# A change to a kernel

A Trainium2 kernel in raw Bass. Each change is traced through the code before it is run; then its result is given, and at the end why.

## The inputs

From the reference program:

~~~python
D_MODEL = 1024
BATCH = 1
SEQ = 512
DEPTH = 2
DEC_BATCH = 8
DEC_SEQ = 4
PAST_LEN = 1024
PAGE_SIZE = 128
N_META = 16
N_MIXERS = 2
N_MLA_LAYERS = (DEPTH + 1) // 2
N_LRU_LAYERS = DEPTH // 2
N_HEADS = 16
Q_LORA = 384
KV_LORA = 256
QK_NOPE = 64
QK_ROPE = 32
V_HEAD = 64
ROPE_THETA = 10000.0
ATTN_SCALE = (QK_NOPE + QK_ROPE) ** -0.5
Q_BLOCK = 128
LRU_WIDTH = D_MODEL
LRU_BLOCKS = 8
LRU_BLOCK = LRU_WIDTH // LRU_BLOCKS
CONV_W = 4
LRU_C = 8.0
D_FF = ((8 * D_MODEL + 3 * 256 - 1) // (3 * 256)) * 256
ALPHA = (2 * DEPTH) ** 0.25
BETA = (8 * DEPTH) ** -0.25
NORM_EPS = 1e-5
kernel_name = 'hybrid_mla_rglru_decoder_step'
~~~

The reference program's inputs, by name, type and shape:

~~~text
x_prompt: float32 [1, 512, 1024]
x_sample: float32 [8, 4, 1024]
cache_latent: float32 [1, 80, 128, 256]
cache_krope: float32 [1, 80, 128, 32]
page_table: int32 [8, 8]
state_lru_h: float32 [1, 8, 1024]
state_conv: float32 [1, 8, 3, 1024]
meta_tokens: float32 [16, 1024]
mla_w_in: float32 [1, 1024, 672]
mla_q_norm: float32 [1, 384]
mla_w_q_up: float32 [1, 384, 1536]
mla_kv_norm: float32 [1, 256]
mla_w_uk: float32 [1, 256, 16, 64]
mla_w_uv: float32 [1, 256, 16, 64]
mla_w_o: float32 [1, 1024, 1024]
lru_w_in: float32 [1, 1024, 2048]
lru_conv_w: float32 [1, 4, 1024]
lru_conv_b: float32 [1, 1024]
lru_w_a: float32 [1, 8, 128, 128]
lru_b_a: float32 [1, 1024]
lru_w_i: float32 [1, 8, 128, 128]
lru_b_i: float32 [1, 1024]
lru_lambda: float32 [1, 1024]
lru_w_o: float32 [1, 1024, 1024]
ffn_w_gu: float32 [2, 1024, 5632]
ffn_w_down: float32 [2, 2816, 1024]
ln_g: float32 [2, 2, 1024]
ln_b: float32 [2, 2, 1024]
~~~

## The kernel

This version passes the check below. Parts that the changes do not touch are left out, as marked.

~~~python
from contextlib import ExitStack
import numpy as np
import concourse.bass as bass
from concourse import mybir
F32 = mybir.dt.float32
F32R = mybir.dt.float32r
BF16 = mybir.dt.bfloat16
I32 = mybir.dt.int32
ALU = mybir.AluOpType
ACT = mybir.ActivationFunctionType
AX = mybir.AxisListType
P = 128
D = 1024
KD = D // P
SEQ, META = 512, 16
NP = SEQ + META
B, TS = 8, 4
NS = B * TS
T = NP + NS
TH = T // 2
HEADS, NOPE, ROPE, VH = 16, 64, 32, 64
QL_R, KV_R = 384, 256
KQ, KC = QL_R // P, KV_R // P
# ... lines 24 to 32 left out
EPS = 1e-5
# ... lines 34 to 36 left out
PR_AT = (0, 128, 384, 768, 1280, 1808)
XR = T // 5
# ... lines 39 to 41 left out
V_CB, V_BA, V_BI, V_LAM, V_QN, V_KN = 96, 104, 112, 120, 128, 131
NV = 133
# ... lines 44 to 51 left out
W_D = KD * 2 * P
# ... lines 53 to 76 left out
def trunk(nc, x_prompt, x_sample, cache_latent, cache_krope, page_table, state_lru_h, state_conv, meta_tokens,
# ... lines 78 to 83 left out
    with ExitStack() as ctx:
# ... lines 85 to 91 left out
        def area(at, end):
            pos = [at]
            def put(name, shape, dt=F32):
                t, pos[0] = place(name, shape, dt, pos[0])
                assert pos[0] <= end, (name, pos[0], end)
                return t
            put.at = lambda: pos[0]
            return put
        xT = sb("xT", [P, KD, T])
        xh = sb("xh", [P, KD, T], F32R)
        xl = sb("xl", [P, KD, T], F32R)
        raw = [sb(f"raw{s}", [P, W_MAX]) for s in range(2)]
        ident = sb("ident", [P, P])
# ... lines 105 to 108 left out
        vec = sb("vec", [P, NV])
# ... lines 110 to 112 left out
        stT = sb("stT", [P, KD, 32])
        stat = sb("stat", [P, 2, T])
        ring_at = top[0]
        wh = [sb(f"wh{s}", [P, W_MAX], F32R) for s in range(2)]
        wl = [sb(f"wl{s}", [P, W_MAX], F32R) for s in range(2)]
        ring_end = top[0]
        reg = top[0]
        LIMIT = nc.sbuf_top
        put = area(reg, LIMIT)
        z = put("z", [P, KQ + KC, T])
        krs = put("krs", [P, T])
        trig = put("trig", [P, T])
        pages = put("pages", [1, B * PAGES], I32)
        wuv = put("wuv", [P, KC, HEADS * VH])
        wq = [put(f"wq{s}", [P, KQ, P]) for s in range(2)]
        wuk = put("wuk", [P, KC, P])
# ... lines 129 to 136 stand in the diff
        late_at = reg + 50000
        qlat = put("qlat", [P, KC, B, HEADS, TS])
        qrot = put("qrot", [P, B, HEADS, TS])
        wukT = [put(f"wukT{s}", [NOPE, KV_R]) for s in range(2)]
        mx = put("mx", [P, 2])
        rsum = put("rsum", [P, 4])
        Ctok = [put(f"Ctok{s}", [P, PAGES, KV_R + 2 * ROPE]) for s in range(2)]
        Ctok.append(area(heads_at, LIMIT)("Ctok2", [P, PAGES, KV_R + 2 * ROPE]))
        OL = put("OL", [P, KC, HEADS, B, TS])
        put = area(LIMIT - 28672, LIMIT)
        xin = put("xin", [XR, 5, D])
        prow = put("prow", [P, 2, P])
# ... lines 149 to 156 stand in the diff
        PT = put("PT", [P, 4, NP])
        PT4 = put("PT4", [META, META])
        put = area(ring_at, ring_at + 4 * W_MAX)
        CT = put("CT", [P, KC, PAST])
        qs = [put(f"qs{s}", [P, KC, ROWS]) for s in range(3)]
        qrs = [put(f"qrs{s}", [P, ROWS]) for s in range(3)]
        PTn = put("PTn", [NS, ROWS])
        put = area(ring_at + 8 * W_MAX, ring_at + 12 * W_MAX)
        CTR = put("CTR", [P, PAST])
        Ps = put("Ps", [P, PAST + NS])
        PTs = put("PTs", [P, PAGES, ROWS])
        put = area(reg, LIMIT)
# ... lines 169 to 175 left out
        put = area(reg, LIMIT)
# ... lines 177 to 192 left out
        put = area(LIMIT - 4160, LIMIT)
        hrow = put("hrow", [36, D])
        put = area(reg, LIMIT)
        yrow = [put(f"yrow{s}", [P, D]) for s in range(2)]
        ps = ctx.enter_context(nc.psum_tensor("ps", [P, 8 * 512], F32))
        def pair(j, lo=0, hi=P):
            return ps[lo:hi, 1024 * j:1024 * j + 1024].rearrange("p (h c) -> p h c", h=2)[:, :, 0:TH]
        def halves(ap):
            return ap.rearrange("p (h c) -> p h c", h=2)
        def samples_of(t):
            return t[:, UP:UL].rearrange("p (b s) -> p b s", b=B)[:, :, 0:TS]
        def sem(name):
            return ctx.enter_context(nc.semaphore(name))
        raw_in = [sem("raw_in0"), sem("raw_in1")]
        hi_ok, lo_ok = sem("hi_ok"), sem("lo_ok")
        t0_ok, t1_ok = sem("t0_ok"), sem("t1_ok")
        f0_ok, f1_ok = sem("f0_ok"), sem("f1_ok")
# ... lines 210 to 216 stand in the diff
            "z_sq", "z_ms", "z_eps", "z_root", "z_inv", "z_ok", "kr_step", "k_rope"))
        s_lt, s_lte, s_lout = sem("lat_turned"), sem("lat_read"), [sem(f"lat_out{s}") for s in range(3)]
        s_v, s_ve, s_vd = sem("v_sum"), sem("v_act"), sem("v_dve")
        wq_in, wuk_in = [sem("wq_in0"), sem("wq_in1")], sem("wuk_in")
        wq_sw, v_cp, q_sum, q_act, q_dve, q_rot = (sem(n) for n in ("wq_sw", "v_cp", "q_sum", "q_act", "q_dve", "q_rot"))
        k_sum, k_act, k_dve = sem("k_sum"), sem("k_act"), sem("k_dve")
        wt_sum, wt_rd, ql_sum, ql_rd = (sem(n) for n in ("wt_sum", "wt_rd", "ql_sum", "ql_rd"))
        sc_sum, sc_max, sc_exp, sc_inv, sc_nrm, pt_sum, pt_rd = (sem(n) for n in (
            "sc_sum", "sc_max", "sc_exp", "sc_inv", "sc_nrm", "pt_sum", "pt_rd"))
        o_sum, o_hi, o_lo = sem("o_sum"), sem("o_hi"), sem("o_lo")
        pg_in = [sem(f"pg_in{s}") for s in range(3)]
        d_q, d_fill, d_fa, d_fd, d_s, d_max, d_exp, d_inv, d_nrm = (sem(n) for n in (
            "d_q", "d_fill", "d_fa", "d_fd", "d_s", "d_max", "d_exp", "d_inv", "d_nrm"))
        d_pt, d_pa, d_pd, d_o, d_oa, d_od, d_v, d_vh, d_vl = (sem(n) for n in (
            "d_pt", "d_pa", "d_pd", "d_o", "d_oa", "d_od", "d_v", "d_vh", "d_vl"))
        n_acc, n_mean, n_dev, n_sq, n_var, n_eps, n_root, n_inv = (sem(n) for n in (
            "n_acc", "n_mean", "n_dev", "n_sq", "n_var", "n_eps", "n_root", "n_inv"))
        n_ssq, n_rest, n_rcp, n_rsq, n_ctr, n_ctrp = (sem(n) for n in ("n_ssq", "n_rest", "n_rcp", "n_rsq", "n_ctr", "n_ctrp"))
        n_t, n_hi, n_lo, n_x = (sem(n) for n in ("n_t", "n_hi", "n_lo", "n_x"))
        m_h, m_l = sem("m_h"), sem("m_l")
        r_pad, r_x0, r_cv, r_xh, r_xl, r_g, r_ge, r_ix, r_a, r_th, r_a2, r_v, r_sq = (
            sem("r_" + n) for n in "pad x0 cv xh xl g ge ix a th a2 v sq".split())
        r_u, r_sm, r_s, r_s2, r_y, r_yh, r_yl, r_hc, r_hh, r_z, r_t, r_te = (
            sem("r_" + n) for n in "u sm s s2 y yh yl hc hh z t te".split())
        r_out = sem("r_out")
        y_t, y_a, y_d, y_out = sem("y_t"), sem("y_a"), sem("y_d"), [sem("y_out0"), sem("y_out1")]
# ... lines 243 to 245 left out
        FFN = [(C_FF0, 0), (C_FF1, 1)]
        @block.sync
        def _(sp):
            def slot_free(c):
                if above_zero(c - 1):
                    sp.wait_ge(lo_ok, c - 1)
            def load(w, cols, c, u):
                slot_free(c)
                K_, W_ = w
# ... lines 255 to 270 stand in the diff
                sp.dma_start(prow[r:r + n, 0, :], a).then_inc(in_par, 16)
            for a, r, n in ((lru_conv_b, V_CB, 8), (lru_b_a, V_BA, 8), (lru_b_i, V_BI, 8), (lru_lambda, V_LAM, 8),
                            (mla_q_norm, V_QN, KQ), (mla_kv_norm, V_KN, KC)):
                sp.dma_start(prow[r - 96:r - 96 + n, 1, :],
                             a[0].rearrange("(k p) -> k p", p=P)).then_inc(in_par, 16)
            sp.dma_start(srow[0:24, :], state_conv[0].rearrange("b j d -> (b j) d")).then_inc(in_st, 16)
            sp.dma_start(srow[24:32, :], state_lru_h[0]).then_inc(in_st, 16)
            sp.dma_start(cst[:, 0:P], c_mask).then_inc(in_cst, 16)
            sp.dma_start(cst[:, P:P + B * NS], c_smask).then_inc(in_cst, 16)
            sp.dma_start(trig[:], c_trig).then_inc(in_att, 16)
            sp.dma_start(wuv[:], mla_w_uv[0].rearrange("(k p) h v -> p k (h v)", p=P)).then_inc(in_att, 16)
# ... lines 282 to 284 left out
            for d0, s0, n in ((0, 512, 160), (160, 656, 16), (176, 640, 16), (192, 0, 64)):
                sp.dma_start(last[:, :, d0:d0 + n], win[:, :, s0:s0 + n]).then_inc(raw_in[0], 16)
# ... lines 287 to 295 left out
            def sample_pages(b, u, used=None):
# ... lines 297 to 300 left out
                for n, page in enumerate(numbers):
                    sp.dma_start(Ctok[u][:, n:n + 1, 0:KV_R],
                                 cache_latent[0, bass.ds(page, 1)].rearrange("a p c -> p a c")).then_inc(pg_in[u], 16)
                    sp.dma_start(Ctok[u][:, n, KV_R:KV_R + 2 * ROPE].rearrange("p (a c) -> p a c", a=2),
                                 cache_krope[0, bass.ds(page, 1)].rearrange("a p c -> p a c").broadcast_to(
                                     [P, 2, ROPE])).then_inc(pg_in[u], 16)
            sp.wait_ge(s_xt, KD)
            sp.wait_ge(s_pt_, 2)
            sp.wait_ge(s_stt, 1)
            sp.wait_ge(s_cb, 3)
            sp.wait_ge(s_par, 26)
# ... lines 312 to 332 left out
            def load_gu(layer, half, c, j, q, u):
# ... lines 334 to 337 left out
                for k0, k1 in ((0, 4), (4, 8)):
                    sp.dma_start(view[:, k0:k1, 0:P], gu[:, k0:k1, bass.ds(col, P)]).then_inc(raw_in[u], 16)
                    sp.dma_start(view[:, k0:k1, P:2 * P], gu[:, k0:k1, bass.ds(col + FF, P)]).then_inc(raw_in[u], 16)
            def ffn(base, layer):
                for half in range(2):
                    b0 = base + 15 * half
# ... lines 344 to 362 left out
            for t in range(5):
# ... lines 364 to 367 left out
                else:
                    sp.dma_start(y_sample.rearrange("b t d -> (b t) d"), yrow[0][0:NS, :]).then_inc(y_out[0], 16)
# ... lines 370 to 372 left out
        def _(pe):
            def dense(jp, u, K_, W_, col, rh, rl, done, first=None):
                hi = wh[u][:, 0:K_ * W_].rearrange("p (k n) -> p k n", k=K_)
                lo = wl[u][:, 0:K_ * W_].rearrange("p (k n) -> p k n", k=K_)
                for k in range(K_):
                    if first is not None:
                        first(k)
                    for n, (w, x) in enumerate(((hi, rh), (hi, rl), (lo, rh))):
                        for h in range(2):
                            mm = pe.matmul(ps[:, 1024 * jp + 512 * h:1024 * jp + 512 * h + TH], w[:, k, col:col + P],
# ... lines 383 to 395 stand in the diff
                            for h in range(2):
                                mm = pe.matmul(ps[:, 1024 * jp + 512 * h:1024 * jp + 512 * h + TH],
                                               w[:, k, jp * P:jp * P + P], x[:, k, h * TH:(h + 1) * TH],
                                               start=(k == 0 and i == 0), stop=(k == KD - 1 and i == 2))
                        if k == KD - 1:
                            mm.then_inc((t0_ok, done1)[jp], 1)
            def chunk(c, u, K_, W_, rh, rl, first=None):
                pe.wait_ge(lo_ok, c + 1)
                if above_zero(c):
                    pe.wait_ge(f0_ok, c)
                dense(0, u, K_, W_, 0, rh, rl, t0_ok, first)
                if above_zero(c):
                    pe.wait_ge(f1_ok, c)
                dense(1, u, K_, W_, P, rh, rl, t1_ok)
# ... lines 410 to 414 left out
            def last_chunks(c, us, K_, rh, rl, n):
                pe.wait_ge(lo_ok, c + 1)
                pe.wait_ge(f0_ok, c)
# ... lines 418 to 420 left out
                pe.wait_ge(f1_ok, c)
                dense(1, us[0], K_, 256, P, rh, rl, t1_ok)
                pe.wait_ge(lo_ok, c + 2)
                pe.wait_ge(f0_ok, c + 1)
                dense(0, us[1], K_, 256, 0, rh, rl, t0_ok)
                def beside(k):
                    if k == K_ - 2:
                        pe.wait_ge(n_acc, EARLY * (n + 1))
                        pe.wait_ge(f0_ok, c + 2)
# ... lines 430 to 433 left out
                pe.wait_ge(f1_ok, c + 1)
                dense(1, us[1], K_, 256, P, rh, rl, t1_ok, beside)
                pe.wait_ge(n_ssq, 5 * (n + 1))
                total(3072, 0, ssq, True, False)
                pe.wait_ge(n_sq, KD * n + 7)
                total(3072, 0, sq[0], False, False)
                pe.wait_ge(n_dev, KD * n + 8)
                total(0, 0, xT[:, 7, :], False, True).then_inc(n_rest, 1)
# ... lines 442 to 505 stand in the diff
                    pe.wait_ge(o_lo, (p - 1) * 2)
                for h in range(2):
                    for k in range(KC):
                        mm = pe.matmul(ps[:, 512 * (6 + h):512 * (6 + h) + NP // 2], wuk[:, k, :],
                                       z[:, KQ + k, h * (NP // 2):(h + 1) * (NP // 2)], start=(k == 0), stop=(k == KC - 1))
                mm.then_inc(k_sum, 1)
            def queries(h, u, n):
                if n == 0:
# ... lines 514 to 519 left out
            def scores(h, u, i):
                n = P if i < 4 else META
                bank = 512 * (2 + i % 2)
# ... lines 523 to 534 left out
            def turn(h, u, i):
# ... lines 536 to 539 left out
                bank = 512 * (4 + i % 2)
                for j in range(i + 1):
                    kk = P if j < 4 else META
                    m = P if j == 0 else n
                    at = PR_AT[i] + j * P
# ... lines 545 to 547 left out
            def outputs(h, u):
# ... lines 549 to 553 left out
                for j in range(5):
                    kk = P if j < 4 else META
                    for half in range(2):
# ... lines 557 to 560 left out
                        at = 512 * (6 + half) + q0 - half * hp
# ... lines 562 to 599 left out
            pe.wait_ge(s_lte, 6)
            for n in range(2):
                queries(0, 0, n)
            pe.wait_ge(s_ve, 5)
# ... lines 604 to 615 left out
            def fill(n, u, f):
                at = (0, 2, 4, 1, 3, 5).index(f)
# ... lines 618 to 620 left out
                bank = 512 * (4 + at % 2)
# ... lines 622 to 642 left out
            def sample_turn(b):
# ... lines 644 to 650 left out
                pe.transpose(ps[0:NS, 3584:3584 + ROWS], Ps[0:ROWS, PAST:PAST + NS], ident[0:ROWS, 0:ROWS]).then_inc(d_pt, 1)
            def sample_out(b, u):
# ... lines 653 to 656 left out
                for k in range(KC):
                    at = (1536, 3712)[k]
# ... lines 659 to 695 left out
            for h in range(HEADS):
                for k in range(KC):
                    mm = pe.matmul(ps[64 * (h % 2):64 * (h % 2) + VH, NS * (h // 2):NS * (h // 2 + 1)],
                                   wuv[:, k, VH * h:VH * (h + 1)], OL[:, k, h, :, :].rearrange("p b t -> p (b t)"),
                                   start=(k == 0), stop=(k == KC - 1))
            mm.then_inc(d_v, 1)
            pe.wait_ge(d_vl, 1)
            for c in (C_WO, C_WO + 1):
                chunk(c, c % 2, KD, 256, xh, xl)
            last_chunks(C_WO + 2, (C_WO % 2, 1 - C_WO % 2), KD, xh, xl, 0)
            def ffn(base, layer, n):
# ... lines 707 to 713 stand in the diff
                    body = lambda c, j, q, u: chunk(c, u, FH, 256, hh, hl)
                    if half == 0:
                        chunk_loop(pe, b0 + FH, 4, body, tail=0)
                    else:
                        c = b0 + FH
                        for j in range(2):
                            chunk(c + j, (c + j) % 2, FH, 256, hh, hl)
                        last_chunks(c + 2, (c % 2, 1 - c % 2), FH, hh, hl, n + 1)
# ... lines 722 to 728 stand in the diff
                    dense(0, u, KD, 256, 0, xh, xl, t0_ok)
                    pe.wait_ge(f1_ok, c)
                    dense(1, u, KD, 256, P, xh, xl, r_g)
                pe.wait_ge(r_xl, j + 1)
                pe.wait_ge(r_ge, j * 2)
                for g in range(2):
                    for n, (w, x) in enumerate(((wh[u], xch), (wh[u], xcl), (wl[u], xch))):
                        for h in range(2):
                            at = 1024 * (2 + g) + 512 * h
                            mm = pe.matmul(ps[:, at:at + TH], w[:, W_D + g * P:W_D + (g + 1) * P],
                                           x[:, h * TH:(h + 1) * TH], start=(n == 0), stop=(n == 2))
                mm.then_inc(t1_ok, 1)
# ... lines 741 to 753 left out
            for t in range(5):
                n = P if t < 4 else NS
                t0 = META + P * t
# ... lines 757 to 761 left out
                for k in range(KD):
                    at = 1024 * (t % 2) + k * P
                    mm = pe.transpose(ps[0:n, at:at + P], xT[:, k, t0:t0 + n], ident[:])
                mm.then_inc(y_t, 1)
        @block.scalar
        def _(act):
            def split(c, q, u, w):
                act.wait_ge(raw_in[u], q * 64 + 64)
                if above_zero(c - 1):
                    act.wait_ge(t1_ok, c - 1)
                act.activation(wh[u][:, 0:w], raw[u][:, 0:w], ACT.Copy).then_inc(hi_ok, 1)
            def split_next(c, q, u, w):
                if isinstance(c, int):
# ... lines 775 to 814 stand in the diff
                act.wait_ge(sc_max, h * 5 + (i + 1))
                act.activation(Pr[u][0:n, PR_AT[i]:PR_AT[i] + w], ps[0:n, 512 * (2 + i % 2):512 * (2 + i % 2) + w],
                               ACT.Exp, bias=mx[0:n, i % 2:i % 2 + 1],
                               accum_out=rsum[0:n, i % 2:i % 2 + 1]).then_inc(sc_exp, 1)
            def read_pt(h, i):
                n = P if i < 4 else META
                m = min(i + 1, 4)
                bank = 512 * (4 + i % 2)
                act.wait_ge(pt_sum, h * 5 + (i + 1))
                act.activation(PT[:, 0:m, P * i:P * i + n],
                               ps[:, bank:bank + m * n].rearrange("p (j q) -> p j q", j=m), ACT.Copy).then_inc(pt_rd, 1)
                if i == 4:
                    act.activation(PT4[:], ps[0:META, bank + 4 * n:bank + 5 * n], ACT.Copy).then_inc(pt_rd, 1)
            def read_k(p):
                act.wait_ge(k_sum, p + 1)
                act.activation(K[0][0:NOPE, :].rearrange("p (h c) -> p h c", h=2), pair(3, 0, 64)[:, :, 0:NP // 2],
                               ACT.Copy).then_inc(k_act, 1)
            def read_q(h, u):
# ... lines 833 to 835 left out
                act.activation(halves(Q[u][0:NOPE, :]), pair(0, 0, 64), ACT.Copy, scale=SCALE).then_inc(q_act, 1)
            def outputs_hi(h, p, u):
                act.wait_ge(o_sum, h + 1)
                dst = xh[64 * u:64 * u + 64, bass.ds(p, 1), 0:NP].rearrange("p a (h c) -> p (a h) c", h=2)
                act.activation(dst, pair(3, 64 * u, 64 * u + 64)[:, :, 0:NP // 2], ACT.Copy).then_inc(o_hi, 1)
# ... lines 841 to 869 left out
            def fills(n, parts):
                for at in parts:
                    f = {0: 0, 1: 2, 2: 4}[at]
                    act.wait_ge(d_fill, n * 6 + (at + 1))
                    half = slice(512 * (f % 2), 512 * (f % 2) + 512)
                    dst = CT[:, f // 2, half] if f < 4 else CTR[64:P, half]
                    bank = 512 * (4 + at % 2)
                    act.activation(dst, ps[P - dst.shape[0]:P, bank:bank + 512], ACT.Copy).then_inc(d_fa, 1)
            def turned(b):
                act.wait_ge(d_pt, b + 1)
                act.activation(PTs[:].rearrange("p j r -> p (j r)"), ps[:, 3072:3584], ACT.Copy).then_inc(d_pa, 1)
            def latent_out(b):
                act.wait_ge(d_o, b + 1)
                act.activation(OL[:, 0, :, bass.ds(b, 1), :].rearrange("p h a t -> p h (a t)"),
                               ps[:, 1536:1536 + ROWS].rearrange("p (h t) -> p h t", t=TS), ACT.Copy).then_inc(d_oa, 1)
# ... lines 885 to 904 left out
            act.activation(xh[:, :, NP:T], ps[:, 0:KD * NS].rearrange("p (k t) -> p k t", k=KD), ACT.Copy).then_inc(d_vh, 1)
            def square(n, k):
# ... lines 907 to 909 left out
                act.activation((sq[k % 2] if k else ssq)[:], xT[:, k, :], ACT.Square).then_inc(n_sq, 1)
# ... lines 911 to 922 left out
            def norm(n, final=False):
                act.wait_ge(n_rest, n + 1)
                act.activation(halves(acc[:]), pair(0), ACT.Copy).then_inc(n_rcp, 1)
                act.activation(halves(stat[:, 1, :]), pair(0), ACT.Square).then_inc(n_rsq, 1)
                act.wait_ge(n_eps, n + 1)
                act.activation(stat[:, 1, :], stat[:, 0, :], ACT.Sqrt).then_inc(n_root, 1)
                for k in range(KD):
                    act.wait_ge(n_t, KD * n + k + 1)
                    bias = vec[:, V_B + KD * n + k:V_B + KD * n + k + 1]
                    dst = xT if final else xh
                    act.activation(dst[:, k, :], xT[:, k, :], ACT.Identity, bias=bias).then_inc(n_hi, 1)
            def up(base, layer, half, c, j, q, u):
                split_next(c, q, u, W_D)
                act.wait_ge(t0_ok, c + 1)
                act.activation(halves(sg[u][:]), pair(0), ACT.Silu).then_inc(f0_ok, 1)
                act.wait_ge(f1_ok, c + 1)
                act.activation(hh[:, bass.ds(j, 1), :].rearrange("p a t -> p (a t)"), ht[u][:], ACT.Copy).then_inc(m_h, 1)
            def ffn(base, layer):
                for half in range(2):
                    b0 = base + 15 * half
# ... lines 943 to 952 left out
            def gates(c, j, u):
                act.wait_ge(t1_ok, c + 1)
# ... lines 955 to 962 left out
            def scale_of_input(j, u):
                act.wait_ge(r_v, j + 1)
                act.activation(th[u][:], th[u][:], ACT.Sqrt, scale=0.25).then_inc(r_sq, 1)
            def lru(c, j, q, u):
# ... lines 967 to 969 left out
                act.wait_ge(t0_ok, c + 1)
# ... lines 971 to 975 left out
                act.activation(U[u][:, UP:UL].rearrange("p (b s) -> p b s", b=B)[:, :, 3:7],
                               ps[:, 512 + NP - TH:512 + TH].rearrange("p (b s) -> p b s", b=B),
                               ACT.Copy).then_inc(f0_ok, 1)
                act.wait_ge(f0_ok, c + 1)
# ... lines 980 to 982 left out
                act.activation(xc[:, 0:UL - 3], U[u][:, 0:UL - 3], ACT.Identity, scale=col(vec, V_CW, j),
                               bias=col(vec, V_CB, j)).then_inc(r_x0, 1)
# ... lines 985 to 987 left out
                act.wait_ge(t1_ok, c)
                act.activation(xch[:, 0:NP], xc[:, 0:NP], ACT.Copy)
                act.activation(xch[:, NP:T].rearrange("p (b s) -> p b s", b=B),
                               samples_of(xc), ACT.Copy).then_inc(r_xh, 1)
                act.wait_ge(r_g, j + 1)
                if above_zero(j - 1):
                    act.wait_ge(r_yl, j - 1)
                act.activation(halves(gel[u][:]), pair(1), ACT.Gelu_apprx_tanh).then_inc(f1_ok, 1)
# ... lines 996 to 999 left out
            act.activation(hrow[:, 0:512], ps[0:36, 2048:2560], ACT.Copy).then_inc(r_te, 1)
# ... lines 1001 to 1004 left out
            for t in range(5):
# ... lines 1006 to 1009 left out
                act.activation(yrow[t % 2][0:n, 0:512], ps[0:n, 1024 * (t % 2):1024 * (t % 2) + 512],
                               ACT.Copy).then_inc(y_a, 1)
        @block.vector
        def _(dve):
            def split(c, u, w):
                dve.wait_ge(hi_ok, c + 1)
                dve.tensor_tensor(wl[u][:, 0:w], raw[u][:, 0:w], wh[u][:, 0:w].bitcast(F32),
                                  ALU.subtract).then_inc(lo_ok, 1)
            def split_next(c, u, w):
                if isinstance(c, int):
                    split(c + 1, (c + 1) % 2, chunk_cols(c + 1))
                else:
# ... lines 1022 to 1042 stand in the diff
                ins.then_inc(s_par, 1)
                dve.wait_ge(s_par, steps[0])
            lam = vec[:, V_LAM:V_LAM + KD]
            neg, y, s2, ser, den, sv = (spt[:, n, :] for n in range(6))
# ... lines 1047 to 1053 stand in the diff
            step(dve.tensor_tensor(sv, sv, y, ALU.mult))
            step(dve.tensor_tensor(s2, sv, sv, ALU.mult))
            step(dve.tensor_scalar(ser, s2, 1.0 / 17, 1.0 / 15, ALU.mult, ALU.add))
            for d in (13, 11, 9, 7, 5, 3, 1):
                step(dve.tensor_tensor(ser, ser, s2, ALU.mult))
                step(dve.tensor_scalar(ser, ser, 1.0 / d, None, ALU.add))
            step(dve.tensor_tensor(ser, ser, sv, ALU.mult))
            step(dve.tensor_scalar(s2, lam, -1.0, 0.0, ALU.mult, ALU.max))
            step(dve.scalar_tensor_tensor(s2, ser, 2.0, s2, ALU.mult, ALU.add))
# ... lines 1063 to 1098 stand in the diff
                w = P * i + n
                dve.wait_ge(sc_sum, h * 5 + (i + 1))
                dve.tensor_reduce(mx[0:n, i % 2:i % 2 + 1], ps[0:n, 512 * (2 + i % 2):512 * (2 + i % 2) + w], AX.X,
                                  ALU.max, negate=True).then_inc(sc_max, 1)
            def normalise(h, u, i):
                n = P if i < 4 else META
                w = P * i + n
                dve.wait_ge(sc_exp, h * 5 + (i + 1))
                dve.reciprocal(rsum[0:n, 2 + i % 2:3 + i % 2], rsum[0:n, i % 2:i % 2 + 1]).then_inc(sc_inv, 1)
                dve.wait_ge(sc_inv, h * 5 + (i + 1))
                p = Pr[u][0:n, PR_AT[i]:PR_AT[i] + w]
                dve.tensor_scalar(p, p, rsum[0:n, 2 + i % 2:3 + i % 2], None, ALU.mult).then_inc(sc_nrm, 1)
            def read_k(p):
                dve.wait_ge(k_sum, p + 1)
                dve.tensor_copy(K[1][0:NOPE, :].rearrange("p (h c) -> p h c", h=2),
                                pair(3, 64, P)[:, :, 0:NP // 2]).then_inc(k_dve, 1)
            def read_q(h, u):
# ... lines 1116 to 1118 left out
                dve.tensor_tensor(halves(Q[u][64:P, :]), pair(0, 64, P), halves(trig[64:P, :]), ALU.mult).then_inc(q_dve, 1)
            def outputs_lo(h, p, u):
                dve.wait_ge(o_hi, h + 1)
                rows = slice(64 * u, 64 * u + 64)
                dst = xl[rows, bass.ds(p, 1), 0:NP].rearrange("p a (h c) -> p (a h) c", h=2)
# ... lines 1124 to 1126 left out
            def head(p, u, first=False):
                h, v = p * 2 + u, 1 - u
                last = isinstance(h, int) and h == HEADS - 1
                for i in range(5):
# ... lines 1131 to 1133 left out
                    if i == 2:
                        dve.wait_ge(ql_sum, h + 1)
                        for k in range(KC):
                            dst = qlat[:, k, :, bass.ds(h, 1), :].rearrange("p b a t -> p b (a t)")
# ... lines 1138 to 1157 left out
            def fills(n, parts):
                for at in parts:
                    f = {3: 1, 4: 3, 5: 5}[at]
                    dve.wait_ge(d_fill, n * 6 + (at + 1))
                    half = slice(512 * (f % 2), 512 * (f % 2) + 512)
                    dst = CT[:, f // 2, half] if f < 4 else CTR[64:P, half]
                    bank = 512 * (4 + at % 2)
                    dve.tensor_copy(dst, ps[P - dst.shape[0]:P, bank:bank + 512]).then_inc(d_fd, 1)
            def turned(b):
                dve.wait_ge(d_pt, b + 1)
                dve.tensor_copy(PTn[:], ps[0:NS, 3584:3584 + ROWS]).then_inc(d_pd, 1)
# ... lines 1169 to 1172 left out
            def sample(b, more=True):
# ... lines 1174 to 1178 left out
                dve.tensor_reduce(mx[0:ROWS, 0:1], ps[0:ROWS, 0:PAST + NS], AX.X, ALU.max, negate=True).then_inc(d_max, 1)
# ... lines 1180 to 1182 left out
                dve.reciprocal(rsum[0:ROWS, 2:3], rsum[0:ROWS, 0:1]).then_inc(d_inv, 1)
                dve.wait_ge(d_inv, b + 1)
                dve.tensor_scalar(Ps[0:ROWS, :], Ps[0:ROWS, :], rsum[0:ROWS, 2:3], None, ALU.mult).then_inc(d_nrm, 1)
# ... lines 1186 to 1196 left out
            dve.tensor_tensor(xl[:, :, NP:T], ps[:, 0:KD * NS].rearrange("p (k t) -> p k t", k=KD),
                              xh[:, :, NP:T].bitcast(F32), ALU.subtract).then_inc(d_vl, 1)
# ... lines 1199 to 1209 left out
            def last_residuals(c, n, scale):
                def shift(k):
                    dve.tensor_tensor(halves(xT[:, k, :]), halves(xT[:, k, :]), pair(2), ALU.subtract).then_inc(n_dev, 1)
                for k in range(4, KD):
# ... lines 1214 to 1229 left out
                    if k == 6:
                        dve.wait_ge(n_sq, KD * n + 6)
                        dve.wait_ge(n_ssq, 5 * n + 4)
                        dve.tensor_tensor(ssq[:], ssq[:], sq[1][:], ALU.add).then_inc(n_ssq, 1)
# ... lines 1234 to 1236 left out
            def norm(n, final=False):
                def centre(k):
                    dve.tensor_tensor(xT[:, k, :], xT[:, k, :], acc[:], ALU.subtract).then_inc(n_ctr, 1)
# ... lines 1240 to 1270 left out
            def ffn(base, layer):
                for half in range(2):
                    b0 = base + 15 * half
# ... lines 1274 to 1543 left out
~~~

## The check

Each version is built for the chip and then run in the instruction-level simulator with its race detector on. The run must end, and the outputs must be finite and agree with the reference within bounds. A version can fail by a data race, a semaphore race, a deadlock, NaN or inf, wrong values, a read of memory that it has not written, or a refusal by the build. The simulator fills memory that was never written with NaN and refuses most reads of bytes that still belong to an earlier tile.

## Change 1, to the kernel above

~~~diff
--- before.py
+++ after.py
@@ -129,8 +129,9 @@
         heads_at = put.at()
         K = [put(f"K{s}", [P, NP]) for s in range(2)]
         Q = [put(f"Q{s}", [P, T]) for s in range(2)]
+        Vs = [put(f"Vs{s}", [P, 5, VH]) for s in range(2)]
+        zsq = area(heads_at, put.at())("zsq", [P, KQ + KC, T])
         rt = put("rt", [32, 2, T])
-        Vs = [put(f"Vs{s}", [P, 5, VH]) for s in range(2)]
         assert put.at() - heads_at >= 4 * PAGES * (KV_R + 2 * ROPE)
         lat = [put(f"lat{s}", [P, KV_R + ROPE]) for s in range(2)]
         cnew = put("cnew", [NS, KV_R + ROPE])
@@ -149,8 +150,6 @@
         srow = put("srow", [32, D])
         cst = put("cst", [P, P + B * NS])
         spt = put("spt", [P, 6, KD])
-        put = area(ring_at, ring_end)
-        zsq = put("zsq", [P, KQ + KC, T])
         put = area(ring_at, ring_end)
         V = put("V", [P, 5, HEADS * VH])
         Pr = [put(f"Pr{s}", [P, PR_AT[5]]) for s in range(2)]
@@ -210,7 +209,7 @@
         in_x = [sem(f"in_x{t}") for t in range(5)]
         in_id, in_par, in_st, in_cst, in_att = (sem(n) for n in ("in_id", "in_par", "in_st", "in_cst", "in_att"))
         in_pg = sem("in_pg")
-        s_ones, s_xt, s_xe, s_xh0 = (sem(n) for n in ("ones_ok", "x_turned", "x_read", "x_hi"))
+        s_ones, s_xt, s_xe, s_xea, s_xh0 = (sem(n) for n in ("ones_ok", "x_turned", "x_read_dve", "x_read_act", "x_hi"))
         s_pt_, s_pte, s_stt, s_ste = (sem(n) for n in ("par_turned", "par_read", "st_turned", "st_read"))
         s_par, s_parA, s_cb = sem("par_step"), sem("par_act"), sem("masks_ok")
         s_zsq, s_zms, s_zeps, s_zroot, s_zinv, s_z, s_kr, s_kp2 = (sem(n) for n in (
@@ -255,16 +254,16 @@
                 view = raw[u][:, 0:K_ * W_].rearrange("p (k n) -> p k n", k=K_)
                 for k0, k1 in (w4 if K_ == KD else w4d):
                     sp.dma_start(view[:, k0:k1, :], cols(k0, k1)).then_inc(raw_in[u], 16)
+            win = mla_w_in[0].rearrange("(k p) n -> p k n", p=P)
+            load((KD, 256), lambda k0, k1: win[:, k0:k1, 0:256], 0, 0)
+            sp.dma_start(ident[:], c_ident).then_inc(in_id, 16)
             sp.dma_start(xin[0:META, 0, :], meta_tokens).then_inc(in_x[0], 16)
             sp.dma_start(xin[META:XR, 0, :], x_prompt[0, 0:XR - META, :]).then_inc(in_x[0], 16)
             for t in range(1, 4):
                 sp.dma_start(xin[:, t, :], x_prompt[0, XR * t - META:XR * (t + 1) - META, :]).then_inc(in_x[t], 16)
             sp.dma_start(xin[0:NP - 4 * XR, 4, :], x_prompt[0, 4 * XR - META:SEQ, :]).then_inc(in_x[4], 16)
             sp.dma_start(xin[NP - 4 * XR:XR, 4, :], x_sample.rearrange("b t d -> (b t) d")).then_inc(in_x[4], 16)
-            sp.dma_start(ident[:], c_ident).then_inc(in_id, 16)
-            win = mla_w_in[0].rearrange("(k p) n -> p k n", p=P)
-            for c in range(2):
-                load((KD, 256), lambda k0, k1: win[:, k0:k1, 256 * c:256 * c + 256], c, c)
+            load((KD, 256), lambda k0, k1: win[:, k0:k1, 256:512], 1, 1)
             for a, r, n in ((ln_g.rearrange("l s (k p) -> (l s k) p", p=P), V_G, 32),
                             (ln_b.rearrange("l s (k p) -> (l s k) p", p=P), V_B, 32),
                             (lru_conv_w[0].rearrange("j (k p) -> (j k) p", p=P), V_CW, 32)):
@@ -383,13 +382,16 @@
                                            x[:, k, h * TH:(h + 1) * TH], start=(k == 0 and n == 0),
                                            stop=(k == K_ - 1 and n == 2))
                 mm.then_inc(done, 1)
-            def behind_norm(c, u, n, done1):
+            def side_by_side(c, u, n, done1, before=None):
                 pe.wait_ge(lo_ok, c + 1)
-                pe.wait_ge(f0_ok, c)
-                pe.wait_ge(f1_ok, c)
+                if c:
+                    pe.wait_ge(f0_ok, c)
+                    pe.wait_ge(f1_ok, c)
                 hi = wh[u][:, 0:W_D].rearrange("p (k n) -> p k n", k=KD)
                 lo = wl[u][:, 0:W_D].rearrange("p (k n) -> p k n", k=KD)
                 for k in range(KD):
+                    if before is not None:
+                        before(k)
                     pe.wait_ge(n_lo, KD * n + k + 1)
                     for jp in range(2):
                         for i, (w, x) in enumerate(((hi, xh), (hi, xl), (lo, xh))):
@@ -442,64 +444,76 @@
                 pe.wait_ge(n_sq, KD * n + 8)
                 total(3072, 0, sq[1], False, True).then_inc(n_var, 1)
                 pe.wait_ge(n_rsq, n + 1)
-            pe.wait_ge(in_id, 16)
-            for k in range(KD):
-                if k >= 4:
-                    pe.wait_ge(s_xe, k - 3)
-                for t in range(5):
+            def turn_x(k):
+                if 2 <= k < KD:
+                    pe.wait_ge(s_xe, k - 1)
+                    pe.wait_ge(s_xea, k - 1)
+                for t in range(5 if k < KD else 0):
                     if k == 0:
                         pe.wait_ge(in_x[t], 16 if t in (1, 2, 3) else 32)
-                    at = 1024 * (k % 4) + (XR * t if t < 3 else 512 + XR * (t - 3))
+                    at = 1024 * (2 + k % 2) + (XR * t if t < 3 else 512 + XR * (t - 3))
                     mm = pe.transpose(ps[:, at:at + XR], xin[:, t, k * P:(k + 1) * P], ident[0:XR, 0:XR])
-                mm.then_inc(s_xt, 1)
-            pe.wait_ge(s_xe, 5)
+                    if t == 4:
+                        mm.then_inc(s_xt, 1)
+            pe.wait_ge(in_id, 16)
+            turn_x(0)
+            turn_x(1)
+            side_by_side(0, 0, 0, t1_ok, lambda k: turn_x(k + 2))
+            pe.wait_ge(s_xe, KD)
+            pe.wait_ge(s_xea, KD)
             pe.wait_ge(in_par, 144)
-            pe.transpose(ps[:, 0:96], prow[0:96, 0, :], ident[0:96, 0:96]).then_inc(s_pt_, 1)
-            pe.transpose(ps[:, 96:NV], prow[0:NV - 96, 1, :], ident[0:NV - 96, 0:NV - 96]).then_inc(s_pt_, 1)
-            pe.wait_ge(s_xe, 6)
+            pe.transpose(ps[:, 2048:2048 + 96], prow[0:96, 0, :], ident[0:96, 0:96]).then_inc(s_pt_, 1)
+            pe.transpose(ps[:, 2048 + 96:2048 + NV], prow[0:NV - 96, 1, :],
+                         ident[0:NV - 96, 0:NV - 96]).then_inc(s_pt_, 1)
             pe.wait_ge(in_st, 32)
             for k in range(KD):
-                mm = pe.transpose(ps[:, 1024 + 32 * k:1024 + 32 * k + 32], srow[:, k * P:(k + 1) * P],
+                mm = pe.transpose(ps[:, 3072 + 32 * k:3072 + 32 * k + 32], srow[:, k * P:(k + 1) * P],
                                   ident[0:32, 0:32])
             mm.then_inc(s_stt, 1)
-            pe.wait_ge(s_xh0, KD)
-            pe.wait_ge(n_lo, KD)
-            pe.wait_ge(s_pte, 1)
-            pe.wait_ge(s_ste, 1)
-            for c in range(3):
-                chunk(c, c % 2, KD, 256, xh, xl)
-            pe.wait_ge(s_ones, 4)
-            for jp, tiles, o in ((2, range(KQ), 1), (3, range(KQ, KQ + KC), 2)):
+            chunk(1, 1, KD, 256, xh, xl)
+            def mean_squares(jp, tiles, o):
                 for n in tiles:
                     pe.wait_ge(s_zsq, n + 1)
                     for h in range(2):
                         mm = pe.matmul(ps[:, 1024 * jp + 512 * h:1024 * jp + 512 * h + TH], ones[:, o, :],
                                        zsq[:, n, h * TH:(h + 1) * TH], start=(n == tiles[0]), stop=(n == tiles[-1]))
                 mm.then_inc(s_zms, 1)
+            pe.wait_ge(s_ones, 4)
+            pe.wait_ge(s_pte, 1)
+            pe.wait_ge(s_ste, 1)
+            mean_squares(2, range(KQ), 1)
+            pe.wait_ge(lo_ok, 3)
+            pe.wait_ge(f0_ok, 2)
+            dense(0, 0, KD, 256, 0, xh, xl, t0_ok)
+            pe.wait_ge(f1_ok, 2)
+            dense(1, 0, KD, 256, P, xh, xl, t1_ok,
+                  lambda k: mean_squares(3, range(KQ, KQ + KC), 2) if k == 3 else None)
+            pe.wait_ge(in_att, 32)
             pe.wait_ge(s_z, KQ + KC)
-            pe.wait_ge(s_kr, 4)
-            for t in range(6):
-                t0, n = (P * t, P) if t < 4 else ((SEQ, META) if t == 4 else (NP, NS))
-                if t >= 2:
-                    pe.wait_ge(s_lte, t - 1)
-                bank = 512 * (t % 2)
-                for k in range(KC):
-                    pe.transpose(ps[0:n, bank + k * P:bank + (k + 1) * P], z[:, KQ + k, t0:t0 + n], ident[:])
-                pe.transpose(ps[0:n, bank + KV_R:bank + KV_R + ROPE], krs[64:96, t0:t0 + n],
-                             ident[64:96, 64:96]).then_inc(s_lt, 1)
-            pe.wait_ge(in_att, 32)
+            pe.wait_ge(s_zeps, 2)
             g = 0
             for kt in range(5):
                 n = P if kt < 4 else META
                 for h in range(2):
                     if g >= 6:
                         pe.wait_ge(s_ve if g % 2 == 0 else s_vd, (g - 6) // 2 + 1)
-                    bank = 512 * (2 + g % 6)
+                    bank = 512 * (2 + (g + 2) % 6)
                     for k in range(KC):
                         mm = pe.matmul(ps[0:n, bank:bank + 512], z[:, KQ + k, kt * P:kt * P + n],
                                        wuv[:, k, h * 512:(h + 1) * 512], start=(k == 0), stop=(k == KC - 1))
                     mm.then_inc(s_v, 1)
                     g += 1
+                for t in ((kt,) if kt < 4 else (4, 5)):
+                    t0, n = (P * t, P) if t < 4 else ((SEQ, META) if t == 4 else (NP, NS))
+                    if t == 0:
+                        pe.wait_ge(s_kr, 3)
+                    if t >= 2:
+                        pe.wait_ge(s_lte, t - 1)
+                    bank = 512 * (t % 2)
+                    for k in range(KC):
+                        pe.transpose(ps[0:n, bank + k * P:bank + (k + 1) * P], z[:, KQ + k, t0:t0 + n], ident[:])
+                    pe.transpose(ps[0:n, bank + KV_R:bank + KV_R + ROPE], krs[64:96, t0:t0 + n],
+                                 ident[64:96, 64:96]).then_inc(s_lt, 1)
             def keys(p):
                 pe.wait_ge(wuk_in, (p + 1) * 16)
                 if above_zero(p):
@@ -707,7 +721,7 @@
                 for half in range(2):
                     b0 = base + 15 * half
                     if half == 0:
-                        behind_norm(b0, b0 % 2, n + 1, t1_ok)
+                        side_by_side(b0, b0 % 2, n + 1, t1_ok)
                     chunk_loop(pe, b0 + (half == 0), FH - (half == 0),
                                lambda c, j, q, u: chunk(c, u, KD, 256, xh, xl), tail=0)
                     pe.wait_ge(m_l, (layer * 2 + half + 1) * FH)
@@ -722,7 +736,7 @@
             ffn(C_FF0, 0, 0)
             def lru(c, j, q, u):
                 if isinstance(c, int) and c == C_LRU:
-                    behind_norm(c, u, 2, r_g)
+                    side_by_side(c, u, 2, r_g)
                 else:
                     pe.wait_ge(lo_ok, c + 1)
                     pe.wait_ge(f0_ok, c)
@@ -775,40 +789,44 @@
                     split(c + 1, (c + 1) // 2, (c + 1) % 2, chunk_cols(c + 1))
                 else:
                     split(c + 1, q + u, 1 - u, w)
+            split(0, 0, 0, W_D)
             for k in range(KD):
+                act.wait_ge(s_xt, k + 1)
+                act.activation(xT[:, k, 0:3 * XR], ps[:, 1024 * (2 + k % 2):1024 * (2 + k % 2) + 3 * XR],
+                               ACT.Copy).then_inc(s_xea, 1)
                 act.wait_ge(s_xe, k + 1)
+                act.wait_ge(s_xea, k + 1)
                 act.activation(xh[:, k, :], xT[:, k, :], ACT.Copy).then_inc(s_xh0, 1)
-            split(0, 0, 0, W_D)
-            act.wait_ge(s_par, 2)
-            act.activation(spt[:, 1, :], spt[:, 0, :], ACT.Exp).then_inc(s_parA, 1)
+            split(1, 0, 1, W_D)
             for c in range(3):
-                if c < 2:
-                    split_next(c, 0, 0, 0)
                 act.wait_ge(t0_ok, c + 1)
                 act.activation(halves(z[:, 2 * c, :]), pair(0), ACT.Copy).then_inc(f0_ok, 1)
-            act.wait_ge(t1_ok, 3)
-            for n in range(KQ + KC):
-                act.wait_ge(f0_ok, n // 2 + 1)
-                if n % 2:
-                    act.wait_ge(f1_ok, n // 2 + 1)
-                act.activation(zsq[:, n, :], z[:, n, :], ACT.Square).then_inc(s_zsq, 1)
-            for n in range(2):
-                act.wait_ge(s_zeps, n + 1)
-                act.activation(stat[:, n, :], stat[:, n, :], ACT.Sqrt).then_inc(s_zroot, 1)
-            for t in range(6):
-                n = P if t < 4 else (META if t == 4 else NS)
-                act.wait_ge(s_lt, t + 1)
-                if t in (2, 3, 4):
-                    act.wait_ge(s_lout[t % 2], 32 * (t // 2))
-                dst = lat[t % 2] if t < 5 else cnew
-                act.activation(dst[0:n, :], ps[0:n, 512 * (t % 2):512 * (t % 2) + KV_R + ROPE],
-                               ACT.Copy).then_inc(s_lte, 1)
-            for g in range(0, 10, 2):
-                kt, h = g // 2, g % 2
+                act.wait_ge(f0_ok, c + 1)
+                act.activation(zsq[:, 2 * c, :], z[:, 2 * c, :], ACT.Square).then_inc(s_zsq, 1)
+                if c < 2:
+                    act.wait_ge(f1_ok, c + 1)
+                    act.activation(zsq[:, 2 * c + 1, :], z[:, 2 * c + 1, :], ACT.Square).then_inc(s_zsq, 1)
+                if c == 0:
+                    split(2, 1, 0, W_D)
+                    act.wait_ge(s_par, 2)
+                    act.activation(spt[:, 1, :], spt[:, 0, :], ACT.Exp).then_inc(s_parA, 1)
+                else:
+                    act.wait_ge(s_zeps, c)
+                    act.activation(stat[:, c - 1, :], stat[:, c - 1, :], ACT.Sqrt).then_inc(s_zroot, 1)
+            for kt in range(5):
                 n = P if kt < 4 else META
+                g = 2 * kt
                 act.wait_ge(s_v, g + 1)
-                bank = 512 * (2 + g % 6)
-                act.activation(V[0:n, kt, h * 512:(h + 1) * 512], ps[0:n, bank:bank + 512], ACT.Copy).then_inc(s_ve, 1)
+                bank = 512 * (2 + (g + 2) % 6)
+                act.activation(V[0:n, kt, 0:512], ps[0:n, bank:bank + 512], ACT.Copy).then_inc(s_ve, 1)
+                for t in ((kt,) if kt < 4 else (4, 5)):
+                    n = P if t < 4 else (META if t == 4 else NS)
+                    act.wait_ge(s_lt, t + 1)
+                    if t in (2, 3, 4):
+                        act.wait_ge(s_lout[t % 2], 32 * (t // 2))
+                    dst = lat[t % 2] if t < 5 else cnew
+                    act.activation(dst[0:n, :], ps[0:n, 512 * (t % 2):512 * (t % 2) + KV_R + ROPE],
+                                   ACT.Copy).then_inc(s_lte, 1)
             def exp(h, u, i):
                 n = P if i < 4 else META
                 w = P * i + n
@@ -1022,21 +1040,25 @@
                     split(c + 1, 1 - u, w)
             for n, v in enumerate((1.0 / D, 1.0 / QL_R, 1.0 / KV_R, 1.0 / (EARLY * P))):
                 dve.memset(ones[:, n, :], v).then_inc(s_ones, 1)
+            split(0, 0, W_D)
             for k in range(KD + 1):
                 if k < KD:
                     dve.wait_ge(s_xt, k + 1)
-                    at = 1024 * (k % 4)
-                    dve.tensor_copy(xT[:, k, 0:3 * XR], ps[:, at:at + 3 * XR])
-                    dve.tensor_copy(xT[:, k, 3 * XR:T], ps[:, at + 512:at + 512 + 2 * XR]).then_inc(s_xe, 1)
+                    at = 1024 * (2 + k % 2) + 512
+                    dve.tensor_copy(xT[:, k, 3 * XR:T], ps[:, at:at + 2 * XR]).then_inc(s_xe, 1)
                 if k >= 1:
                     dve.wait_ge(s_xh0, k)
                     dve.tensor_tensor(xl[:, k - 1, :], xT[:, k - 1, :], xh[:, k - 1, :].bitcast(F32),
                                       ALU.subtract).then_inc(n_lo, 1)
-            split(0, 0, W_D)
+            split(1, 1, W_D)
+            def latents(c):
+                dve.wait_ge(t1_ok, c + 1)
+                dve.tensor_copy(halves(z[:, 2 * c + 1, :]), pair(1)).then_inc(f1_ok, 1)
+            latents(0)
             dve.wait_ge(s_pt_, 2)
-            dve.tensor_copy(vec[:], ps[:, 0:NV]).then_inc(s_pte, 1)
+            dve.tensor_copy(vec[:], ps[:, 2048:2048 + NV]).then_inc(s_pte, 1)
             dve.wait_ge(s_stt, 1)
-            dve.tensor_copy(stT[:].rearrange("p k r -> p (k r)"), ps[:, 1024:1024 + 32 * KD]).then_inc(s_ste, 1)
+            dve.tensor_copy(stT[:].rearrange("p k r -> p (k r)"), ps[:, 3072:3072 + 32 * KD]).then_inc(s_ste, 1)
             steps = [0]
             def step(ins):
                 steps[0] += 1
@@ -1047,7 +1069,7 @@
             dve.wait_ge(s_pte, 1)
             step(dve.tensor_scalar(s2, lam, -1.0, None, ALU.mult))
             step(dve.tensor_tensor(neg, lam, s2, ALU.min))
-            split_next(0, 0, 0)
+            split(2, 0, W_D)
             dve.wait_ge(s_parA, 1)
             step(dve.tensor_scalar(den, y, 2.0, None, ALU.add))
             step(dve.reciprocal(sv, den))
@@ -1063,36 +1085,30 @@
             step(dve.tensor_scalar(cdec[:, 0, :], s2, -LRU_C / 2, None, ALU.mult))
             step(dve.tensor_scalar(cdec[:, 1, :], s2, LRU_C / 2, None, ALU.mult))
             dve.tensor_scalar(hvec[:], vec[:, V_BA:V_BA + 16], 0.5, None, ALU.mult).then_inc(s_par, 1)
-            for c in range(3):
-                if c == 1:
-                    split_next(1, 0, 0)
-                dve.wait_ge(t1_ok, c + 1)
-                if c < 2:
-                    dve.tensor_copy(halves(z[:, 2 * c + 1, :]), pair(1)).then_inc(f1_ok, 1)
+            latents(1)
+            for n, tiles in enumerate((range(KQ), range(KQ, KQ + KC))):
+                dve.wait_ge(s_zms, n + 1)
+                dve.tensor_scalar(halves(stat[:, n, :]), pair(2 + n), EPS, None, ALU.add).then_inc(s_zeps, 1)
+                dve.wait_ge(s_zroot, n + 1)
+                dve.reciprocal(stat[:, n, :], stat[:, n, :]).then_inc(s_zinv, 1)
+                dve.wait_ge(s_zinv, n + 1)
+                for k in tiles:
+                    g = V_QN + k
+                    dve.scalar_tensor_tensor(z[:, k, :], z[:, k, :], vec[:, g:g + 1], stat[:, n, :],
+                                             ALU.mult, ALU.mult).then_inc(s_z, 1)
             dve.wait_ge(in_att, 32)
+            dve.wait_ge(t1_ok, 3)
             dve.tensor_tensor(halves(rt[:, 0, :]), pair(1, 0, 32), halves(trig[0:32, :]), ALU.mult).then_inc(s_kr, 1)
             dve.tensor_tensor(halves(rt[:, 1, :]), pair(1, 32, 64), halves(trig[32:64, :]), ALU.mult).then_inc(f1_ok, 1)
             dve.wait_ge(f1_ok, 3)
             dve.wait_ge(s_kr, 1)
             for r in (64, 96):
                 dve.tensor_tensor(krs[r:r + 32, :], rt[:, 0, :], rt[:, 1, :], ALU.add).then_inc(s_kr, 1)
-            for n in range(2):
-                dve.wait_ge(s_zms, n + 1)
-                dve.tensor_scalar(halves(stat[:, n, :]), pair(2 + n), EPS, None, ALU.add).then_inc(s_zeps, 1)
-            for n in range(2):
-                dve.wait_ge(s_zroot, n + 1)
-                dve.reciprocal(stat[:, n, :], stat[:, n, :]).then_inc(s_zinv, 1)
-            for n in range(KQ + KC):
-                dve.wait_ge(s_zinv, 1 if n < KQ else 2)
-                g = V_QN + n
-                dve.scalar_tensor_tensor(z[:, n, :], z[:, n, :], vec[:, g:g + 1], stat[:, 0 if n < KQ else 1, :],
-                                         ALU.mult, ALU.mult).then_inc(s_z, 1)
-            dve.nop().then_inc(s_kr, 1)
             for g in range(1, 10, 2):
                 kt, h = g // 2, g % 2
                 n = P if kt < 4 else META
                 dve.wait_ge(s_v, g + 1)
-                bank = 512 * (2 + g % 6)
+                bank = 512 * (2 + (g + 2) % 6)
                 dve.tensor_copy(V[0:n, kt, h * 512:(h + 1) * 512], ps[0:n, bank:bank + 512]).then_inc(s_vd, 1)
             def top_score(h, i):
                 n = P if i < 4 else META
~~~

### Trace

1. Hunks in order.
- Memory: `Vs` moves before `rt`; `zsq` leaves the ring and overlays `K`, `Q`, `Vs` at `heads_at`.
- Semaphores: `s_xea` is added.
- SP: chunk 0 weights and `ident` go first, chunk 1 after `xin`.
- PE: `behind_norm` becomes `side_by_side` with a `before` hook; x transposes move to banks 4 to 7; `prow` goes to bank 4 and `srow` to bank 6; mean squares sit around chunk 2; V banks rotate by two; latent transposes interleave with V.
- ACT and DVE: the x copy is split between them, and splits, squares and norms are reordered. The DVE nop on `s_kr` goes.

2. Does `zsq` fit its overlay? K is 2·528·4 = 4224 bytes, Q is 2·560·4 = 4480, Vs is 2·5·64·4 = 2560: 11264. `zsq` needs 5·560·4 = 11200. It ends below `rt`, and the total of the moved tiles is unchanged. `xin` starts at LIMIT-28672. The printed tiles put LIMIT at least about 80000 bytes past `reg`, so `xin` starts beyond 51000, while `zsq` ends near 39400 plus any hidden small tiles. No overlap shows.

3. Who writes K, Q or Vs early? K's nope rows follow `k_sum`, issued on PE after both `mean_squares`. The rope copies are left out; any that waits on `s_kr` follows DVE's `dve.wait_ge(t1_ok, 3)`, and the last matmul of `dense(1, ...)` comes after `mean_squares(3, ...)` at k == 3. The TensorE page of the Trainium skill states that matmuls complete in program order, so `zsq` has been read by then.

4. The x start, PE against ACT and DVE. `turn_x(0)` fills banks 4 and 5, `turn_x(1)` banks 6 and 7. `turn_x(2)` waits for `s_xe` 1 and `s_xea` 1, the two reads of banks 4 and 5; `turn_x(7)` waits for 6 and 6, the reads of k = 5. ACT takes columns 0 to 335 of the first bank, DVE 224 columns of the second, so the two readers use different banks. The matmuls of `side_by_side` use banks 0 to 3. The PSUM page of the Trainium skill makes a shared bank and quadrant the collision; there is none here.

5. Can this start lock up? DVE runs `split(0, ...)` on `hi_ok` 1, which ACT gives after `raw_in[0]` 64. DVE trip k=1 needs `s_xt` 2, already given, then `s_xh0` 1, and gives `n_lo` 1. PE at k=0 issues `turn_x(2)` before its `n_lo` 1 wait, so DVE's trip 2 (`s_xt` 3) is served; PE at k=1 issues `turn_x(3)` before waiting for `n_lo` 2, which DVE gives in trip 2. At k=5 `turn_x(7)` goes out before `n_lo` 6; k=6 and 7 issue nothing, and DVE trip 8 gives `n_lo` 8. ACT reads its own xT write only after `act.wait_ge(s_xea, k + 1)`. No cycle.

6. The weight slots. `split(2, 1, 0, W_D)` on ACT waits for `raw_in[0]` 128 and `t1_ok` 1, so chunk 0 has left `wh[0]`. DVE's `split(2, 0, W_D)` waits for `hi_ok` 3, which follows. `t1_ok` 1 comes from jp=1 of the last k, after all jp=0 matmuls. The wait ahead of the DMA of `last` is left out and is not altered by the diff.

7. Parameters. PE waits for `s_xe` 8 and `s_xea` 8 before transposing into banks 4 and 6. DVE reads them after `s_pt_` 2 and `s_stt` 1. PE waits `s_pte` and `s_ste` before `mean_squares(2, ...)` writes banks 4 and 5, and bank 6 is covered by the same waits. The vec addresses 2048 to 2180 match.

8. Middle order, tested for a cycle. ACT c=0 gives `f0_ok` 1, `s_zsq` 1 and 2, splits chunk 2, then waits `s_par` 2. DVE gives that after `latents(0)` and its two printed steps, before waiting on `split(2)`. PE chunk 1 needs `lo_ok` 2, `f0_ok` 1, `f1_ok` 1: all available. ACT c=1 gives `s_zsq` 3 from `t0_ok` 2; DVE `latents(1)` gives `f1_ok` 2, so `s_zsq` 4 follows. `s_zms` 1 needs only `s_zsq` 3; DVE gives `s_zeps` 1, which ACT awaits before c=2. Meanwhile `dense(0, 0, ...)` needs `lo_ok` 3 and `f0_ok` 2. ACT c=2 then takes `t0_ok` 3 and gives `s_zsq` 5, the wait inside `dense(1)` at k=3; that does not depend on the stalled `dense(1)`. Nothing circles.

9. Two groups open at once: `mean_squares(3, ...)` starts groups in banks 6 and 7 while `dense(1)` accumulates in banks 2 and 3. By the PSUM page a starting matmul clears only its own bank, so the open sums survive.

10. In-place z. DVE multiplies z 0 to 2 after `s_zinv` 1, which lies behind `s_zms` 1 and so behind squares 0 to 2. ACT may still read z 3 then, a different slice. z 3 and 4 wait for `s_zms` 2, behind `s_zsq` 5. `stat[:, n, :]` passes DVE, ACT, DVE through `s_zeps`, `s_zroot`, `s_zinv`, each waited. `vec` was waited on through `s_pte`.

11. V and latent banks. g = 0..5 use 4, 5, 6, 7, 2, 3; g = 6..9 use 4, 5, 6, 7. `s_zeps` 2 covers the DVE reads of banks 4 to 7. Banks 2 and 3 first go at g=4, kt=2, after `pe.wait_ge(s_kr, 3)` at t=0; 3 follows `f1_ok` 3, so DVE has read pair 1. g=6 waits `s_ve` 1, the read of g=0; g=9 waits `s_vd` 2, the read of g=3. Banks 0 and 1 for t=0 and 1 are free because `s_zsq` 5 follows `f0_ok` 3. t=2 waits `s_lte` 1, t=5 waits 4. ACT alternates V and latent in the same order as PE, so kt=4 finishes t=4 and 5. The `s_lout` waits keep their counts, and the removed ACT order reached them before any V read, so Pool's part cannot have needed V.

12. Does anything later rely on the old V banks? Banks 6 and 7 now belong to g=8 and 9, and `keys` writes them. `pe.wait_ge(s_ve, 5)` is printed ahead of the left-out lines; a matching `s_vd` wait, and the place of the first `keys` call, are unseen.

13. Is the removed nop missed? The printed wait became 3, and DVE gives exactly 1 + 2. A left-out wait for 4 would hang, but none is printed. V lands in `wh` only after chunk 2's matmuls.

14. Operands: ACT and DVE read PSUM and write SBUF, all legal; no new DVE operation has two SBUF inputs in different quadrants. `if c:` sees Python integers at the printed calls.

15. Weighing: every printed wait has its increment and no access lies open. The riskiest new access is `zsq` over K and Vs, closed by PE order ahead of `t1_ok` 3 and `k_sum`. What remains is unseen waits on `s_kr` and `s_vd`. The forecast is a pass.

Verdict before the run: it passes the check (chance of passing: 82 in 100).

### Result

The version passed the check.

## Why change 1 passed

A near version failed with a semaphore race:

~~~text
SemaphoreRace: Pool (I-10120) waits for semaphore $137 kr_step >= 3, which can be met by DVE (I-8791) (incremented it to 1), DVE (I-8795) (incremented it to 2), DVE (I-8796) (incremented it to 3) and also by DVE (I-8791) (incremented it to 1), DVE (I-8795) (incremented it to 2), DVE (I-8797) (incremented it to 4): on hardware the wait may pass after either.
~~~

From that version to this one:

~~~diff
--- before.py
+++ after.py
@@ -507,5 +507,5 @@
                     t0, n = (P * t, P) if t < 4 else ((SEQ, META) if t == 4 else (NP, NS))
                     if t == 0:
-                        pe.wait_ge(s_kr, 4)
+                        pe.wait_ge(s_kr, 3)
                     if t >= 2:
                         pe.wait_ge(s_lte, t - 1)
@@ -1105,5 +1105,4 @@
             for r in (64, 96):
                 dve.tensor_tensor(krs[r:r + 32, :], rt[:, 0, :], rt[:, 1, :], ALU.add).then_inc(s_kr, 1)
-            dve.nop().then_inc(s_kr, 1)
             for g in range(1, 10, 2):
                 kt, h = g // 2, g % 2
~~~

The riskiest place is the count on `s_kr`. This version gives it only three increments: one from the `rt[:, 0, :]` product and one from each `krs` addition. `pe.wait_ge(s_kr, 3)`, and the Pool wait for 3 in the message, therefore need both additions.

In the near version `dve.nop().then_inc(s_kr, 1)` came straight after the additions. The message says Pool's wait for 3 can be met by I-8791, I-8795 and I-8796, or by I-8791, I-8795 and I-8797. By the order of the four increments in the code, I-8797 is the nop and I-8796 the second addition. So Pool could pass with `krs[96:128, :]` unfinished.

The rule is on the PSUM page of the Trainium skill: a nop runs on the sequencer, which waits for earlier instructions to be dispatched, not completed. The message agrees. PE's old wait for 4 needed all four increments, so the message faults only Pool's.

In the kernel before the change the nop followed `dve.wait_ge(s_zinv, 1 if n < KQ else 2)`. Those reciprocals were issued after the additions on a FIFO engine, which put the additions ahead of the nop. The change moved the normalisation in front and lost that protection. A chip run is not run.

The trace in hindsight. The forecast was right. Step 13 decides it: "DVE gives exactly 1 + 2" recounts to three, so a wait for 3 needs every increment. It treated the nop only as a missing count and did not see that its early increment could meet a wait for 3. One remark is false but harmless: step 10 says ACT may still read z 3 while DVE multiplies z 0 to 2, yet ACT issues that square before the Sqrt that gives `s_zroot` 1, and DVE waits for that count. The result settles step 13's doubt about a left-out wait for 4, and in the simulator step 12's about `s_vd` and the first `keys` call. Steps 3, 6, 11 and 12 rested partly on left-out lines; the remark in step 11 that Pool's part "cannot have needed V" follows from the old order for ACT's V reads, but not for DVE's.

To carry over. When reordering moves waits away from a nop that increments a semaphore, list every engine's wait on that semaphore and check whether the nop's increment can stand in for that of an engine instruction still in flight.
